# A change to a kernel

A Trainium2 kernel in raw Bass. Each change is traced through the code before it is run; then its result is given, and at the end why.

## The inputs

From the reference program:

~~~python
D_MODEL = 1024
BATCH = 1
SEQ = 256
DEPTH = 2
N_META = 16
HEAD_DIM = 64
A_Q_HEADS = D_MODEL // HEAD_DIM
A_KV_HEADS = A_Q_HEADS // 4
IDX_HEADS = 8
IDX_DIM = 64
B_HEADS = D_MODEL // HEAD_DIM
D_FF = 4 * D_MODEL
BLOCK = 128
TOPK_MAX = 256
ROPE_THETA = 10000.0
EPS = 1e-6
N_A = DEPTH // 2
N_B = DEPTH - N_A
A_Q_W = A_Q_HEADS * HEAD_DIM
A_KV_W = A_KV_HEADS * HEAD_DIM
IDX_Q_W = IDX_HEADS * IDX_DIM
A_SPLITS = (A_Q_W, A_Q_W + A_KV_W, A_Q_W + 2 * A_KV_W,
            A_Q_W + 2 * A_KV_W + IDX_Q_W, A_Q_W + 2 * A_KV_W + IDX_Q_W + IDX_DIM)
A_IN_W = A_SPLITS[-1] + IDX_HEADS
B_W = B_HEADS * HEAD_DIM
KV_IN_W = 2 * B_W + B_HEADS
N_MIXERS = 2
N_CONV_LAYERS = (DEPTH + N_MIXERS - 1) // N_MIXERS
N_ATTN_LAYERS = DEPTH // N_MIXERS
CONV_WIDTH = 3
ATT_HEADS = 8
ATT_HEAD_DIM = D_MODEL // (2 * ATT_HEADS)
Q_BLOCK = 128
PEER_HEADS = 8
PEER_KEYS = 128
PEER_N_EXPERTS = PEER_KEYS * PEER_KEYS
PEER_TOPK = 16
PEER_QK_DIM = 256
PEER_HALF = PEER_QK_DIM // 2
def setup_inputs(seed=0):
    out = dict(first_inputs(seed))
    for name, value in second_inputs(seed + 1).items():
        if name != "x":
            out[name + "_2"] = value
    return out
def setup_inputs(seed=0):
    import zlib
    import numpy as np
    out = dict(_drawn_inputs(seed))
    spreads = {}
    factors = {'a_q_gain': 8.0,
     'a_k_gain': 8.0,
     'kv_norm': 6.09,
     'kv_k_gain': 8.0,
     'b_q_gain': 8.0,
     'attn_subln_g_2': 23.29}
    for name, (base, spread) in spreads.items():
        noise = np.random.default_rng([zlib.crc32(name.encode()), seed]).standard_normal(out[name].shape)
        drawn = base * np.exp(spread * noise) if base else spread * noise
        out[name] = __import__('jax').numpy.asarray(drawn.astype(out[name].dtype))
    for name, factor in factors.items():
        out[name] = (out[name] * factor).astype(out[name].dtype)
    return out
~~~

## The kernel

This version passes the check below. Parts that the changes do not touch are left out, as marked.

~~~python
import math
from contextlib import ExitStack
import numpy as np
import concourse.bass as bass
from concourse import mybir
F32 = mybir.dt.float32
F32R = mybir.dt.float32r
U32 = mybir.dt.uint32
ALU = mybir.AluOpType
ACT = mybir.ActivationFunctionType
AX = mybir.AxisListType
P = 128
# ... lines 13 to 21 left out
CPT = TILE_N // P
# ... lines 23 to 41 left out
G_KI, G_QI, G_KV, G_Q = 0, 1, 2, 3
G_AOUT = 5
# ... lines 44 to 71 left out
def build(nc, xT_in, w_stream, ada_w, tab_in, vec_in, alibi_in, subkeys, experts, lam_in, subln_in, out):
    ctx = ExitStack()
    with ctx:
# ... lines 75 to 81 left out
        wring = sb("wring", [P, 2, CPT, KC, P])
        wlo = twin("wlo", [P, 2, CPT, KC, P], at)
        xT = sb("xT", [P, KC, T])
        whi = sb("whi", [P, CPT, KC, P], F32R)
# ... lines 86 to 244 left out
        xa2 = hT[:, :, 0:SEQ]
        def table(name):
            at, n = TAB[name]
            return tab[:, at:at + n]
        def vcol(name, i=0, n=1):
            at, _ = VEC[name]
            return vec[:, at + i:at + i + n]
        ident, ones = table("ident"), table("ones")
        causal = table("causal")
        x2 = xT[:, :, N_META:T]
        x_landed, const_landed, alibi_landed = sem("x_landed"), sem("const_landed"), sem("alibi_landed")
        lam_landed = sem("lam_landed")
        sk_landed = sem("sk_landed")
        w_landed = [[sem(f"w_landed{s}_{c}") for c in range(CPT)] for s in range(2)]
        hi_done, lo_done = sem("hi_done"), sem("lo_done")
        hn_hi, hn_split, kv_hi, kv_split = sem("hn_hi"), sem("hn_split"), sem("kv_hi"), sem("kv_split")
        ot_split, h1_hi, h1_split = sem("ot_split"), sem("h1_hi"), sem("h1_split")
        mod_hi, mod_split, zc_hi, zc_split = sem("mod_hi"), sem("mod_split"), sem("zc_hi"), sem("zc_split")
        lin_done = sem("lin_done")
        sq_ready, ss_ready, rt_ready, hn_ready = sem("sq_ready"), sem("ss_ready"), sem("rt_ready"), sem("hn_ready")
        res_done = sem("res_done")
        dve_seq, act_seq, pool_seq = sem("dve_seq"), sem("act_seq"), sem("pool_seq")
        ki_roped, wi_ready, qi_roped, v_ready = sem("ki_roped"), sem("wi_ready"), sem("qi_roped"), sem("v_ready")
        pair_sq, pair_ss, pair_rt, pair_done = sem("pair_sq"), sem("pair_ss"), sem("pair_rt"), sem("pair_done")
        logit_done, logit_relu, logit_used = sem("logit_done"), sem("logit_relu"), sem("logit_used")
        ident_ready = sem("ident_ready")
        s_done, sm_done, nmx_done, exp_done = sem("s_done"), sem("sm_done"), sem("nmx_done"), sem("exp_done")
        p_scaled, pt_done, pt_copied, pt_copied2, pv_done = (
            sem("p_scaled"), sem("pt_done"), sem("pt_copied"), sem("pt_copied2"), sem("pv_done"))
        ot_done, ot_copied = sem("ot_done"), sem("ot_copied")
        relu_done, h1_done = sem("relu_done"), sem("h1_done")
        fz_done, fln_done, c_ready = sem("fz_done"), sem("fln_done"), sem("c_ready")
        ada_landed = [sem(f"ada_landed{s}") for s in range(3)]
        silu_done, ada_used, ada_red, ada_ready = sem("silu_done"), sem("ada_used"), sem("ada_red"), sem("ada_ready")
        mod_ready, xa_ready = sem("mod_ready"), sem("xa_ready")
        conv_copied, conv_z, conv_ready = sem("conv_copied"), sem("conv_z"), sem("conv_ready")
        xn_ready, mean_done, xc_done, sq2_done, var_done, rt2_done, ln_done = (
            sem("xn_ready"), sem("mean_done"), sem("xc_done"), sem("sq2_done"), sem("var_done"), sem("rt2_done"),
            sem("ln_done"))
        hrow_done, hrow_copied, pq_copied, sk_done, sc_copied = (
            sem("hrow_done"), sem("hrow_copied"), sem("pq_copied"), sem("sk_done"), sem("sc_copied"))
        ts_shift, ts_exp, idx_ready, gate_ready = sem("ts_shift"), sem("ts_exp"), sem("idx_ready"), sem("gate_ready")
        g_landed = [sem(f"g_landed{r}") for r in range(RING)]
        slot_used = [sem(f"slot_used{r}") for r in range(RING)]
        dot_done, diag_ready, f_copied, ft_done = (
            sem("dot_done"), sem("diag_ready"), sem("f_copied"), sem("ft_done"))
        d_qk, d_v, d_s, d_smd, d_nm, d_exp, d_ad, d_ptd, d_ptc, d_pvd, d_oc, d_sqd, d_ssd, d_rtd, d_on = (
            sem("d_qk"), sem("d_v"), sem("d_s"), sem("d_smd"), sem("d_nm"), sem("d_exp"), sem("d_ad"), sem("d_ptd"),
            sem("d_ptc"), sem("d_pvd"), sem("d_oc"), sem("d_sqd"), sem("d_ssd"), sem("d_rtd"), sem("d_on"))
        lam_sum, lam_exp = sem("lam_sum"), sem("lam_exp")
        out_done = sem("out_done")
        quads = [[(r, x) for r in range(3) for x in range(4)], [(r, x) for r in (1, 2) for x in range(4)]]
        N_QUADS = [len(q) for q in quads]
        def before(layer, n, count):
            return sum(count(r) for r, x in (quads[0] + quads[1])[:n + N_QUADS[0] * layer])
        def quad_no(layer, n):
            return n + N_QUADS[0] * layer
        def turns(layer, n):
            return before(layer, n, lambda r: r + 1)
        def copies(layer, n):
            return before(layer, n, lambda r: min(r + 1, 2))
        def copies2(layer, n):
            return before(layer, n, lambda r: int(r == 2))
        def outs(layer, n):
            return 2 * quads[0][n][0] + 1 if layer == 0 else 6 + n
        items_d = [(r, h) for r in range(2) for h in range(A_HEADS)]
        Q_BANK = (0, 2, 6, 0)
        block = ctx.enter_context(nc.Block())
        @block.sync
        def _(sp):
            sp.dma_start(xT[:, :, :], xT_in).then_inc(x_landed, 16)
            sp.dma_start(vec[:, :], vec_in).then_inc(const_landed, 16)
            sp.dma_start(tab[:, :], tab_in).then_inc(const_landed, 16)
            for g in range(N_TILES):
                for c in range(CPT):
                    if g >= 2:
                        sp.wait_ge(lin_done, CPT * (g - 2) + CHUNK_FREE.get(g - 2, (1, 2, 3, 4))[c])
                    sp.dma_start(wring[:, g % 2, c], w_stream[g, c]).then_inc(w_landed[g % 2][c], 16)
            sp.wait_ge(ln_done, 4 * KC)
            sp.dma_start(out, x2).then_inc(out_done, 16)
# ... lines 325 to 338 stand in the diff
                    n, r = s // PK, s % RING
                    turn = (2 * SLOTS * layer + s) // RING
                    if s % PK == 0:
                        pool.wait_ge(idx_ready, STEPS * layer + n + 1)
                    if turn:
                        pool.wait_ge(slot_used[r], turn)
                    pool.indirect_dma_start(
                        g_ring[:, r], None, experts[layer],
                        bass.IndirectOffsetOnAxis(idx[:, s // SLOTS, s % SLOTS:s % SLOTS + 1], 0)).then_inc(g_landed[r], 16)
                for c in range(CPT):
                    split_lo(g0 + 1, c)
                pool.wait_ge(hrow_done, 4 * layer + 4)
                for s in range(RING):
                    gather(s)
                    if s % 2:
                        split_lo(g0 + 2, s // 2)
                for c in range(CPT):
                    split_lo(g0 + 3, c)
                for s in range(RING, 2 * SLOTS):
                    gather(s)
        @block.tensor
        def _(pe):
            mm = nc.tensor.matmul
            def parts(hi, lo, n0, n1):
                return lambda kc: (hi[:, kc, n0:n1], lo[:, kc, n0:n1])
            def wparts(g, kc, c0, c1):
                if c1 - c0 <= P:
                    c, cols = c0 // P, slice(c0 % P, c0 % P + c1 - c0)
                    return whi[:, c, kc, cols], wlo[:, g % 2, c, kc, cols]
                cs = slice(c0 // P, c1 // P)
                return whi[:, cs, kc], wlo[:, g % 2, cs, kc]
            def mm3(dst, a, b, start, stop):
                mm(dst, a[0], b[0], start=start, stop=False)
                mm(dst, a[0], b[1], start=False, stop=False)
                return mm(dst, a[1], b[0], start=False, stop=stop)
            def chunk(g, c, dst, rhs, ready=None):
                pe.wait_ge(lo_done, CPT * g + c + 1)
                for kc in range(KC):
                    if ready:
                        ready(kc)
                    last = mm3(dst, wparts(g, kc, c * P, (c + 1) * P), rhs(kc), kc == 0, kc == KC - 1)
                last.then_inc(lin_done, 1)
            def rows(g, c0, n, dst, lhs, inc):
                pe.wait_ge(lo_done, CPT * g + -(-(c0 + n) // P))
                for kc in range(KC):
                    last = mm3(dst, lhs(kc), wparts(g, kc, c0, c0 + n), kc == 0, kc == KC - 1)
                if inc:
                    last.then_inc(lin_done, inc)
            def after(sem_, n):
                return lambda kc: pe.wait_ge(sem_, n + kc + 1)
            def norm_sums(i, n0):
                for kc in range(KC):
                    pe.wait_ge(sq_ready, 8 * i + kc + 1)
                    last = mm(banks[4][:, 0:T - n0], ones[:, 0:P], sqT[:, kc, n0:T], start=kc == 0, stop=kc == KC - 1)
                last.then_inc(ss_ready, 1)
            def attention(layer):
                N = N_QUADS[layer]
                def scores(n):
                    r, x = quads[layer][n]
                    q0, nq = ROWS[r]
                    w = q0 + nq
                    at = quad_no(layer, n)
                    if layer == 0:
                        for half in range(2):
                            for b in range(4):
                                if n and half == 0:
                                    pe.wait_ge(sm_done, 4 * (at - 1) + b + 1)
                                g = slice(32 * b, 32 * b + 32)
                                last = mm(banks[b][0:nq, 0:w], qA[g, 2 * x + half, q0:w], kA[g, half, 0:w], start=half == 0,
                                          stop=half == 1)
                                if half:
                                    last.then_inc(s_done, 1)
                    else:
                        for b in range(4):
                            if n:
                                pe.wait_ge(sm_done, 4 * (at - 1) + b + 1)
                            g = slice(64 * (b % 2), 64 * (b % 2) + 64)
                            mm(banks[b][0:nq, 0:w], qB[g, 2 * x + b // 2, q0 - N_META:w - N_META], kB[g, 2 * x + b // 2, 0:w],
                               start=True, stop=False)
                        for b in range(4):
# ... lines 419 to 493 left out
            def mlp(layer, n0):
# ... lines 495 to 497 left out
                def up(p, s, wait):
                    for c in range(CPT):
                        if wait:
                            pe.wait_ge(relu_done, p * (2 * CPT) + (32 * layer + CPT * (s - 1) + c + 1))
                        pe.wait_ge(lo_done, p * (2 * CPT) + (CPT * (g0 + s) + c + 1))
# ... lines 503 to 513 left out
                for j in range(2):
                    if layer and j:
                        ada_reduce(2)
                    for kb in range(4):
# ... lines 518 to 520 left out
                        for c in range(CPT):
# ... lines 522 to 525 left out
                            pe.wait_ge(lo_done, CPT * g + c + 1)
# ... lines 527 to 572 left out
            for n in range(4):
                g, c, b = G_Q + n // 2, 2 * (n % 2), Q_BANK[n]
# ... lines 575 to 588 left out
            out_proj(G_AOUT, T, h_all, 0)
# ... lines 590 to 594 left out
            pe.wait_ge(lo_done, CPT * G_F + CPT)
# ... lines 596 to 798 left out
        def _(act):
# ... lines 800 to 805 left out
            def split_hi(g, c, free=0, p=0):
# ... lines 807 to 809 left out
                nc.scalar.copy(whi[:, c], wring[:, g % 2, c]).then_inc(hi_done, 1)
# ... lines 811 to 939 left out
            for n in range(1, 5):
                g, c = G_Q + (n - 1) // 2, 2 * ((n - 1) % 2)
# ... lines 942 to 948 left out
            split_his(G_AOUT + 1)
            last_tile(G_AOUT + 1, 1, 0)
# ... lines 951 to 1137 left out
        def _(dve):
# ... lines 1139 to 1149 left out
            def split_lo(g, c, p=0):
                dve.wait_ge(hi_done, p * (2 * CPT) + (CPT * g + c + 1))
                v.tensor_tensor(wlo[:, g % 2, c], wring[:, g % 2, c], whi[:, c].bitcast(F32), ALU.subtract).then_inc(lo_done, 1)
            def split_los(g):
                for c in range(CPT):
                    split_lo(g, c)
            def lo_part(dst, src, hi, hi_sem, n, done):
                dve.wait_ge(hi_sem, n)
                v.tensor_tensor(dst, src, hi.bitcast(F32), ALU.subtract).then_inc(done, 1)
# ... lines 1159 to 1173 left out
            def rope(a, b, out_a, out_b, done):
# ... lines 1175 to 1180 left out
                mark(v.tensor_tensor(out_a, rope_t[:, 0], rope_t[:, 1], ALU.subtract))
# ... lines 1182 to 1196 left out
            def residual(g0, n0, last_of_tile, beside):
                for x in range(2):
                    for g in range(g0 + x * last_of_tile, g0 + (x + 1) * last_of_tile - 1):
                        for c in range(CPT):
                            split_lo(g + 1, c)
                            if c < beside[g - g0]:
                                ada_part()
                    for c in range(CPT):
# ... lines 1205 to 1210 left out
                        split_lo(g + 1, c)
# ... lines 1212 to 1270 left out
                        src = banks[7][:, :].rearrange("p (c q) -> p c q", c=4)[:, 0:4 - 2 * layer, 0:nq]
                        lo_part(hTl[:, piece, q0:q0 + nq], src, hTh[:, piece, q0:q0 + nq], ot_copied, unit + 1, ot_split)
                for n in range(N + 3):
                    if n < N:
                        masked(n)
                    if 1 <= n < N + 1:
                        scaled(n - 1)
                    if 2 <= n < N + 2:
                        turned(n - 2)
                    for _ in range(parts[n]):
                        ada_part()
                    if n >= 3:
                        out_lo(n - 3)
                    if layer == 0 and n < 7:
                        select_round(2)
                        if n == 6:
                            select_round(2)
                            keys_selected(2)
            def squares(layer, n):
                g0 = G_W1[layer]
                def hidden(p, m):
                    return h1T[:, bass.ds(p * (2 * CPT) + m, 1), 0:n].rearrange("p a n -> p (a n)")
                def hidden_lo(p, m):
                    at = bass.ds(p * (2 * CPT) + m, 1)
                    flat = lambda a: a[:, at, 0:n].rearrange("p a n -> p (a n)")
                    lo_part(flat(h1l), hidden(p, m), flat(h1h), h1_hi, p * (2 * CPT) + (32 * layer + m + 1), h1_split)
                def two(p, s, before):
                    for c in range(CPT):
                        m = CPT * s + c
                        dve.wait_ge(relu_done, p * (2 * CPT) + (32 * layer + m + 1))
                        v.tensor_tensor(hidden(p, m), relu_buf[:, c, 0:n], relu_buf[:, c, 0:n], ALU.mult).then_inc(h1_done, 1)
                        split_lo(g0 + s + 1, c, p)
                        if before or c >= 2:
                            hidden_lo(p, m - 2)
                two(0, 0, False)
                two(0, 1, True)
                with dve.Fori(1, 4) as p:
                    two(p, 0, True)
                    two(p, 1, True)
                hidden_lo(0, 30)
                hidden_lo(0, 31)
            dve.wait_ge(x_landed, 16)
            dve.wait_ge(const_landed, 32)
            split_los(0)
            norm_scale(0, 0, [(hT, hTh, hTl, "attn_norm", 0, hn_hi, hn_split, 0)])
            dve.wait_ge(lin_done, CPT * G_KI + 2)
            rope(banks[0][:, 0:T], banks[1][:, 0:T], kiA[:, 0], kiA[:, 1], ki_roped)
            split_los(1)
            for j in range(2):
                dve.wait_ge(lin_done, CPT * G_QI + 2 * j + 2)
                if j == 0:
                    dve.wait_ge(ki_roped, 1)
                else:
                    dve.wait_ge(qi_roped, 1)
                rope(banks[2 * j][:, 0:T], banks[2 * j + 1][:, 0:T], qiA[:, 2 * j], qiA[:, 2 * j + 1], qi_roped)
                split_lo(2, 2 * j)
                split_lo(2, 2 * j + 1)
            def ada_add(b):
                dve.wait_ge(ada_red, b + 1)
                link(v.tensor_tensor(adaM[:, b], banks[5][:, 0:24], vcol("ada_b", 24 * b, 24), ALU.add))
                v.tensor_scalar(adaM[:, b, 8:24], adaM[:, b, 8:24], 1.0, None, ALU.add).then_inc(ada_ready, 1)
            def pair_norm(n, b, gain, out_a, out_b):
                dve.wait_ge(pair_rt, n + 1)
                link(v.reciprocal(rinv[:, 1], rt[:, n % 2]))
                mark(v.scalar_tensor_tensor(pairn[:, 0], banks[b][:, 0:T], vcol(gain, 0), rinv[:, 1], ALU.mult, ALU.mult))
                link(v.scalar_tensor_tensor(pairn[:, 1], banks[b + 1][:, 0:T], vcol(gain, 1), rinv[:, 1], ALU.mult, ALU.mult))
                rope(pairn[:, 0], pairn[:, 1], out_a, out_b, pair_done)
                dve.wait_ge(pair_done, n + 1)
            dve.wait_ge(qi_roped, 2)
            split_los(3)
            pair_norm(0, 0, "gain_k", kA[:, 0], kA[:, 1])
            dve.wait_ge(wi_ready, 1)
            for n in range(2 * IDX_HEADS):
                r, h = 1 + n // IDX_HEADS, n % IDX_HEADS
                w = sum(ROWS[r])
                dve.wait_ge(logit_relu, n + 1)
                if h:
                    dve.wait_ge(logit_used, n)
                before = scoreA[:, r - 1, 0:w] if h else causal[:, T - w:T]
                v.scalar_tensor_tensor(scoreA[:, r - 1, 0:w], reluA[:, n % 2, 0:w], wiA[:, 8 * (r - 1) + h:8 * (r - 1) + h + 1],
# ... lines 1351 to 1365 stand in the diff
            norm_scale(1, 0, [(hT, hTh, hTl, "mlp_norm", 0, hn_hi, hn_split, 8)])
            squares(0, T)
            residual(G_W2[0], 0, 4, (3, 3, 3, 3, 3, 3, 3, 0))
            norm_scale(2, 0, [(kvT, kvh, kvl, "kv_norm", 0, kv_hi, kv_split, 0), (hT, hTh, hTl, "attn_norm", 8, hn_hi, hn_split, 16)])
            ada_add(0)
            split_los(G_BK)
            dve.wait_ge(fz_done, 1)
            link(v.tensor_scalar(fz[0:16, 3], fz[0:16, 0], 0.0, None, ALU.min))
            dve.wait_ge(fln_done, 1)
            link(v.tensor_tensor(fz[0:16, 3], fz[0:16, 3], fz[0:16, 2], ALU.subtract))
            link(v.tensor_tensor_scan(cT[0:16], ones[0:16, 0:T], fz[0:16, 3], 0.0, ALU.mult, ALU.add))
            link(v.tensor_copy(cth[0:16], cT[0:16]))
            v.tensor_tensor(ctl[0:16], cT[0:16], cth[0:16].bitcast(F32), ALU.subtract).then_inc(c_ready, 1)
            def chunk_norms(g0, n0, w, gain, dst):
                for x in range(8):
                    n = 5 + n0 + x
                    split_lo(g0 + x // CPT + 1, x % CPT)
                    if x % 2:
                        ada_part()
                    dve.wait_ge(pair_rt, n + 1)
                    dve.wait_ge(pair_done, n)
                    link(v.reciprocal(rinv[:, 1, 0:w], rt[:, n % 2, 0:w]))
                    v.scalar_tensor_tensor(dst[:, x], banks[x % CPT][:, 0:w], vcol(gain), rinv[:, 1, 0:w], ALU.mult,
                                           ALU.mult).then_inc(pair_done, 1)
            chunk_norms(G_BK, 0, T, "gain_bk", kB)
            split_los(G_BV + 1)
            split_los(G_BV + 2)
            chunk_norms(G_BQ, 8, SEQ, "gain_bq", qB)
            attention(1)
            residual(G_BOUT, N_META, 1, (3, 3))
            norm_scale(3, N_META, [(hT, hTh, hTl, "mlp_norm", 8, hn_hi, hn_split, 24)])
            ada_add(1)
            squares(1, SEQ)
            residual(G_W2[1], N_META, 4, (4, 4, 4, 3, 4, 4, 3, 0))
            dve.wait_ge(ada_ready, 1)
            def modulate_chunk(i, dst, c):
                v.tensor_scalar(dst[:, c, 0:SEQ], x2[:, c], adaM[:, i, 8 + c:9 + c], adaM[:, i, c:c + 1], ALU.mult,
                                ALU.add).then_inc(mod_ready, 1)
            def modulate_lo(i, dst, c):
                lo_part(hTl[:, c, 0:SEQ], dst[:, c, 0:SEQ], hTh[:, c, 0:SEQ], mod_hi, 8 * i + c + 1, mod_split)
            def layer_norm(i, dst=None):
                dve.wait_ge(xn_ready, (8, 24, 32, 48)[i])
                dve.wait_ge(mean_done, i + 1)
                for c in range(KC):
                    v.tensor_tensor(xnT[:, c], xnT[:, c], banks[4][:, 0:SEQ], ALU.subtract).then_inc(xc_done, 1)
                dve.wait_ge(rt2_done, i + 1)
                link(v.reciprocal(rinv[:, 0, 0:SEQ], rt[:, 0, 0:SEQ]))
                dve.wait_ge(xc_done, 8 * i + 8)
                scaled = []
                for n in range(KC + 4):
                    if n < KC:
                        mark(v.scalar_tensor_tensor(xnT[:, n], xnT[:, n], vcol("ln_g", 8 * i + n), rinv[:, 0, 0:SEQ], ALU.mult,
                                                    ALU.mult))
                        scaled.append(seq[0])
                    if 1 <= n < KC + 1:
                        c = n - 1
                        dve.wait_ge(dve_seq, scaled[c])
                        v.tensor_scalar(x2[:, c], xnT[:, c], vcol("ln_b", 8 * i + c), None, ALU.add).then_inc(ln_done, 1)
                    if 2 <= n < KC + 2:
                        dve.wait_ge(ln_done, 8 * i + n - 1)
                        if dst is not None:
                            modulate_chunk(i + 1, dst, n - 2)
                    if n >= 4 and dst is not None:
                        modulate_lo(i + 1, dst, n - 4)
            def mixer_residual(i, g0):
                link(v.tensor_scalar(xaT, x2, ALPHA, None, ALU.mult))
                for k in range(KC):
                    dve.wait_ge(lin_done, CPT * g0 + k + 1)
                    v.scalar_tensor_tensor(xnT[:, k], banks[k % CPT][:, 0:SEQ], adaM[:, i, 16 + k:17 + k], xaT[:, k],
                                           ALU.mult, ALU.add).then_inc(xn_ready, 1)
                    split_lo(g0 + k // CPT + 1, k % CPT)
            def top16(rows, pump):
                for src, vals, inds in rows:
                    mark(v.max(vals[:, 0:8], src))
                pump()
                settle()
                for src, vals, inds in rows:
                    v.max_index(inds[:, 0:8], vals[:, 0:8], src)
                for src, vals, inds in rows:
                    mark(v.match_replace(src, vals[:, 0:8], src, GONE))
                pump()
                settle()
# ... lines 1448 to 1490 left out
            def peer_layer(layer):
# ... lines 1492 to 1514 left out
                for n in range(STEPS):
# ... lines 1516 to 1520 left out
                    if n == 2:
                        dve.wait_ge(lin_done, CPT * (G_PQ[layer] + 4))
                        v.tensor_scalar(xa2, x2, ALPHA, None, ALU.mult).then_inc(xa_ready, 1)
                        if G_PQ[layer] + 4 < N_TILES:
                            split_los(G_PQ[layer] + 4)
# ... lines 1526 to 1545 left out
            for g in range(G_CONV + 1, G_CONV + 5):
                split_los(g)
            dve.wait_ge(conv_copied, 16)
            tap_done = {}
            for n in range(KC + 6):
                if n < KC:
                    dve.wait_ge(lin_done, CPT * G_CONV + 16 + n + 1)
                    v.tensor_tensor(zT[:, n, 2:SEQ + 2], banks[n % CPT][:, 0:SEQ], gcT[:, n], ALU.mult).then_inc(conv_z, 1)
                    split_lo(G_CONV + 5 + n // CPT, n % CPT)
# ... lines 1555 to 1585 left out
            link(v.tensor_tensor(lneg, lexp[:, 1:2], lexp[:, 0:1], ALU.subtract))
            link(v.tensor_scalar(lneg, lneg, -LAM_INIT, None, ALU.add))
            for g in range(G_QKV + 1, G_WO + 1):
                split_los(g)
# ... lines 1590 to 1732 left out
~~~

## The check

Each version is built for the chip and then run in the instruction-level simulator with its race detector on. The run must end, and the outputs must be finite and agree with the reference within bounds. A version can fail by a data race, a semaphore race, a deadlock, NaN or inf, wrong values, a read of memory that it has not written, or a refusal by the build. The simulator fills memory that was never written with NaN and refuses most reads of bytes that still belong to an earlier tile. The race detector takes semaphore waits and drains, with what follows from them, as order. Queue order serves between TensorE's matmuls and transposes, except in the row-tile case below; on another engine it does not order a compute instruction's write after an earlier compute instruction's read, whatever the distance. It also counts as data races, when nothing orders them, two engines on one PSUM bank and 32-partition quadrant, reads included; two matmuls from different row tiles of one tiling mode into one bank and quadrant; and two Pool instructions in which different Q7 cores both read or both write the same 16 partitions, the cores being counted from each operand's start partition. A wait on an engine's compute instruction covers its earlier compute instructions. Most reads of SBUF or PSUM bytes last written under another tensor's name are refused, padding included.

## Change 1, to the kernel above

~~~diff
--- before.py
+++ after.py
@@ -325,14 +325,18 @@
             sp.wait_ge(out_done, 16)
         @block.gpsimd
         def _(pool):
+            def split_lo(g, c):
+                pool.wait_ge(hi_done, CPT * g + c + 1)
+                nc.gpsimd.tensor_tensor(wlo[:, g % 2, c], wring[:, g % 2, c], whi[:, c].bitcast(F32), ALU.subtract).then_inc(lo_done, 1)
             pool.wait_ge(w_landed[1][3], 16)
             for n in range(96):
+                if n == 3:
+                    for g in (G_Q + 1, G_AOUT):
+                        for c in range(CPT):
+                            split_lo(g, c)
                 if n >= 3:
                     pool.wait_ge(ada_used, n - 2)
                 pool.dma_start(ada_ring[n % 3], ada_w[n]).then_inc(ada_landed[n % 3], 16)
-            def split_lo(g, c):
-                pool.wait_ge(hi_done, CPT * g + c + 1)
-                nc.gpsimd.tensor_tensor(wlo[:, g % 2, c], wring[:, g % 2, c], whi[:, c].bitcast(F32), ALU.subtract).then_inc(lo_done, 1)
             for layer in range(2):
                 g0 = G_PQ[layer]
                 def gather(s):
@@ -1351,15 +1355,11 @@
                                        before, ALU.mult, ALU.add).then_inc(logit_used, 1)
             dve.wait_ge(logit_used, 2 * IDX_HEADS)
             for n in range(1, 5):
-                if n < 3:
-                    split_lo(4, 2 * n - 2)
-                    split_lo(4, 2 * n - 1)
                 pair_norm(n, Q_BANK[n - 1], "gain_q", qA[:, 2 * n - 2], qA[:, 2 * n - 1])
                 if n == 2:
                     for _ in range(TOPK // 8):
                         select_round(1)
                     keys_selected(1)
-            split_los(5)
             dve.wait_ge(silu_done, 1)
             attention(0)
             residual(G_AOUT, 0, 1, (3, 3))
~~~

### Trace

1. Hunk by hunk.
 - Hunk 1 defines the Pool `split_lo` earlier. At `n == 3` of the `ada_w` loop it runs eight splits, tiles 4 (`G_Q + 1`) and 5 (`G_AOUT`). They touch `wlo`, `wring`, `whi`, `hi_done` and `lo_done`, and delay DMAs 3 to 95.
 - Hunk 2 removes DVE's tile 4 splits from the pair loop, and `split_los(5)`, with their waits `hi_done >= 17..24`.

2. Are the counts kept? With CPT 4 (`(1, 2, 3, 4)[c]`), DVE takes `lo_done` to 16 with `split_los(3)`. Pool adds 17 to 20 for tile 4 and 21 to 24 for tile 5, and DVE resumes at `split_lo(6, 0)`, which waits `hi_done >= 25`. Each tile is split exactly once, and the totals agree with `pe.wait_ge(lo_done, CPT * g + c + 1)`.

3. Is the operand set legal? Pool subtracts SBUF from SBUF, all 128 partitions. The Trainium skill bars GpSimd from PSUM, and no operand here is in PSUM. The peer layers' Pool code has this same instruction form. The shared port with VectorE costs time only.

4. Can Pool deadlock at `n == 3`? It waits `hi_done >= 17`, then up to 24. The high part of (5,c) overwrites `whi[:, c]`, so it must follow PE's tile 4, which needs `lo_done` 17 to 20 from Pool itself, already issued. Tile 4's outputs for chunks 2 and 3 need banks freed by `pair_norm`, and no `ada_part` is printed on DVE before `attention(0)`. DMAs 0, 1 and 2 are out before the block. So nothing upstream of `hi_done` 24 appears to need DMA 3, and the suspected cycle does not form.

5. Handover DVE to Pool: could Pool's 17th increment overtake DVE's 14th to 16th, so that PE's wait for tile 3 is met by the wrong increment? Pool (4,0) needs `hi_done` 17, hence tile 3 chunk 0 multiplied, since `whi[:, 0]` is one buffer. That product goes to `Q_BANK[0] = 0`, which `pair_norm(0, 0, ...)` reads on DVE after `split_los(3)`. PE cannot overwrite bank 0 before that read, and a wait on it covers all of `split_los(3)`. The PE wait itself is in lines left out; the bank reuse requires it.

6. Data hazards of the moved splits. Pool (4,c) writes `wlo[:, 0, c]`, last read by PE for tile 2; `hi_done` 17+c follows tile 3's chunk c, later in PE's queue. Pool (5,c) writes `wlo[:, 1, c]`, last read for tile 3; `hi_done` 21+c follows tile 4. The SP refill of slot 0 for tile 6 waits on `lin_done` of tile 4, whose matmuls waited on Pool's `lo_done`. Act's next write of `whi[:, c]` follows PE in the same way. `wring` bytes were landed before Act read them, and `hi_done` carries that to Pool.

7. Which DVE waits vanished? The removed `hi_done` waits also placed DVE behind Act. `pair_norm(n)` still opens with `pair_rt >= n + 1`, and `silu_done` stands before `attention(0)`. For n = 4, `pair_rt >= 5` follows the sums over tile 4's result, so PE's reads of `hTl` precede DVE's later writes there. `pair_norm` ends with its own wait on `pair_done`, so consecutive ones need no split between.

8. Handover Pool to DVE: `residual(G_AOUT, 0, 1, (3, 3))` runs `split_lo(6, 0)` after tile 5 chunk 0, which proves `lo_done >= 21` only. Could DVE's increment meet PE's wait of 22 while Pool (5,1) is unfinished? By that chain alone, yes. A second chain exists: `attention(0)` on DVE runs `ada_part()` `parts[n]` times. A fourth part must wait for DMA 3 in `ada_ring[0]`, which Pool issues after all eight splits. The printed `beside` sums give 6 + 21 + 8 + 6 + 26 = 67 of 96, leaving about 29 for the two attentions, so a fourth part in `attention(0)` is likely. `parts` and `ada_part` are left out.

9. Does that DMA's landing prove the splits complete? The Trainium skill has Pool DMAs written by Q7 cores 0 and 1, and says consecutive Pool instructions are not a barrier between cores. The check lets a wait on an engine's compute instruction cover its earlier compute instructions; whether a DMA counts so is the remaining doubt. In time, the attention separates the two by far.

10. Weighing: no certain fault on the printed lines, no cycle, counts intact, data hazards closed by `hi_done` and `lin_done`. The riskiest new access is Pool's `lo_done` increment for tile 5 beside DVE's for tile 6, closed by `ada_landed` through DMA 3 in `pool.dma_start(ada_ring[n % 3], ada_w[n])`. A pass is forecast; a semaphore race there is the chief alternative.

Verdict before the run: it passes the check (chance of passing: 62 in 100).

### Result

The version failed with a semaphore race.

~~~text
SemaphoreRace: DVE (I-18744) increments semaphore 114:lo_done from 24 to 25 and is not ordered after PE (I-3956)'s wait for it >= 22, which can be met by Pool (I-653) (incremented it to 22) and also by this update: on hardware the wait may pass after either.
~~~

## Trying a fix

Step 8's handover is the fault: DVE's 25 from `split_lo(6, 0)` is ordered after Pool's 21, not its 22. Step 9's doubt about DMA 3 proves real. DVE must wait for Pool's 24 before `residual(G_AOUT, 0, 1, (3, 3))`, its first later increment of `lo_done`.

~~~diff
--- before.py
+++ after.py
@@ -1363,4 +1363,5 @@
             dve.wait_ge(silu_done, 1)
             attention(0)
+            dve.wait_ge(lo_done, CPT * (G_AOUT + 1))
             residual(G_AOUT, 0, 1, (3, 3))
             norm_scale(1, 0, [(hT, hTh, hTl, "mlp_norm", 0, hn_hi, hn_split, 8)])
~~~

The wait asks for 4 * 6 = 24, all of Pool's increments, so DVE's 25 follows every increment that PE's waits for 22, 23 and 24 count. The message shows the count at 24 before DVE's update, so the wait can be met and adds no cycle. Attention had already run without a report. A later ordering that the removed `hi_done` waits supplied is the remaining risk, and a small one, since `split_lo(6, 0)` waits for `hi_done` 25. Chance of passing: 90 in 100.

The patched version passed the check.

The run confirms that the wait for 24 closes the reported race; the patched version was not run on a chip. It cures the fault and keeps both moved tiles on Pool, giving up the overlap of DVE's tile 6 splits with Pool's unfinished tile 5 splits. "all of Pool's increments" is false: the peer layers add more. The message names no DMA, so "Step 9's doubt about DMA 3 proves real" guesses at left-out `ada_part` lines.

## Why change 1 failed

The deciding rule is the check's reading of a counting wait. An increment that the wait did not count is safe when it is ordered after the wait, or after the increments that the wait counted; DVE's first tile 6 split was ordered after neither. In the passing kernel `split_los(5)` ran on DVE, so one engine made all these increments in sequence.

On a chip a semaphore count carries no author, and the Trainium skill calls the engines unsynchronized, so a late Pool split could give stale weights. Whether timing across `attention(0)` ever allows it is not run, so harm is unclear.

The trace in hindsight. Step 8 reached the fault and then let it go, for a fourth `ada_part()` in `attention(0)` whose count and waits it could not see. Its terms do add up to 67, though the 8 comes from `chunk_norms` and not from `beside`, but 29 remaining parts do not show that four fall there before the increment.

Step 9 named the right doubt, whether the DMA covers the earlier splits, and then set it aside by appeal to time. A landed `ada_ring` transfer shows that the DMA was issued and finished, which the check does not take as completion of Pool's earlier compute. Elapsed time in attention is no order either. The message does not tell whether the fourth part was missing there or the DMA did not carry the order.

The printed lines were enough to suspect the race strongly: Pool and DVE both increment `lo_done`, DVE's `split_lo` waits only on `hi_done`, and no DVE wait printed in the failing version is on `lo_done`. Step 10 then called the gap that step 8 had found closed through DMA 3, and the message shows that it was not. Step 5's handover at 16 has no added wait in the patched version, which passed, so the check found enough order there.

To carry over. When increments of one counting semaphore move to a second engine, check at each handover that the next engine's increments are ordered after each earlier wait that they could also meet, or after the increments which that wait counted. The order must follow from waits or drains that are in the code, not from elapsed time or an inferred DMA chain.
